# Expert phase start-up: unit 0 peeled out of the pair loop on TensorE and ScalarE, its gather interleaved with its gate/up products, pair loop re-indexed

A Trainium2 kernel in raw Bass, reviewed for correctness before it was run.

## The reference

~~~python
import jax, jax.numpy as jnp
from jax import lax
import numpy as np
D_MODEL = 2048
BATCH = 1
SEQ = 512
DEPTH = 1
CONV_GROUPS = 8
CONV_WIDTH = D_MODEL // 2
CONV_K = 3
SGU_GROUPS = 8
SGU_WIDTH = D_MODEL // 2
SGU_GROUP_DIM = SGU_WIDTH // SGU_GROUPS
CHUNK = 128
N_BRANCH = 2
BRANCH_WIDTH = CONV_WIDTH
D_IN = 3 * CONV_WIDTH + 2 * SGU_WIDTH + N_BRANCH * D_MODEL
N_EXPERT_GROUPS = 4
EXPERTS_PER_GROUP = 8
N_EXPERTS = N_EXPERT_GROUPS * EXPERTS_PER_GROUP
TOP_K = 2
D_EXPERT = D_MODEL // 4
MOE_BLOCK = 128
EPS = 1e-6
kernel_name = "hybrid_conv_sgu_hmoe_block"
def rmsnorm(x, g):
    xf = x.astype(jnp.float32)
    y = xf * lax.rsqrt(jnp.mean(xf * xf, axis=-1, keepdims=True) + EPS)
    return (y * g.astype(jnp.float32)).astype(x.dtype)
def layernorm(x, g, b):
    xf = x.astype(jnp.float32)
    mu = jnp.mean(xf, axis=-1, keepdims=True)
    xc = xf - mu
    var = jnp.mean(xc * xc, axis=-1, keepdims=True)
    y = xc * lax.rsqrt(var + EPS)
    return (y * g.astype(jnp.float32) + b.astype(jnp.float32)).astype(x.dtype)
def hybrid_mixer(xn, w_in, b_gate, conv_w, ln_v_g, ln_v_b, sgu_w, sgu_b, w_branch, w_out):
    bsz, s, _ = xn.shape
    proj = xn @ w_in
    c_pre, b_post, xa, z, gates = jnp.split(
        proj, [CONV_WIDTH, 2 * CONV_WIDTH, 3 * CONV_WIDTH, 3 * CONV_WIDTH + 2 * SGU_WIDTH], axis=-1)
    xc = c_pre * xa
    xp = jnp.pad(xc, ((0, 0), (CONV_K - 1, 0), (0, 0)))
    conv = conv_w[0] * xp[:, 0:s]
    for k in range(1, CONV_K):
        conv = conv + conv_w[k] * xp[:, k:k + s]
    y_a = b_post * conv
    z = jax.nn.gelu(z)
    u, v = jnp.split(z, 2, axis=-1)
    v = layernorm(v, ln_v_g, ln_v_b)
    v = v.reshape(bsz, s // CHUNK, CHUNK, SGU_GROUPS, SGU_GROUP_DIM)
    causal = jnp.tril(jnp.ones((CHUNK, CHUNK), dtype=bool))
    ws = jnp.where(causal[None], sgu_w, jnp.zeros_like(sgu_w))
    mixed = jnp.einsum('gts,bnsgc->bntgc', ws, v) + sgu_b.T[:, :, None]
    y_b = u * mixed.reshape(bsz, s, SGU_WIDTH)
    branches = jnp.stack([y_a, y_b], axis=2)
    br = jnp.einsum('bsrw,rwd->bsrd', branches, w_branch)
    g = jax.nn.sigmoid(gates + b_gate).reshape(bsz, s, N_BRANCH, D_MODEL)
    merged = jnp.sum(g * br, axis=2)
    return merged @ w_out
def hier_moe(xn, router_g, router_g_b, router_e, router_e_b, w_gate, w_up, w_down):
    bsz, s, d = xn.shape
    n = bsz * s
    xt = xn.reshape(n, d)
    g_logits = (xt @ router_g + router_g_b).astype(jnp.float32)
    g_prob = jax.nn.softmax(g_logits, axis=-1)
    g_idx = jnp.argmax(g_logits, axis=-1)
    g_w = jnp.take_along_axis(g_prob, g_idx[:, None], axis=1)[:, 0]
    e_logits = (xt @ router_e + router_e_b).astype(jnp.float32).reshape(n, N_EXPERT_GROUPS, EXPERTS_PER_GROUP)
    e_sel = jnp.take_along_axis(e_logits, g_idx[:, None, None], axis=1)[:, 0]
    e_prob = jax.nn.softmax(e_sel, axis=-1)
    top_w, top_i = lax.top_k(e_prob, TOP_K)
    top_w = top_w / jnp.sum(top_w, axis=-1, keepdims=True)
    expert_id = (g_idx[:, None] * EXPERTS_PER_GROUP + top_i).astype(jnp.int32)
    weight = (g_w[:, None] * top_w).astype(xt.dtype)
    a = n * TOP_K
    flat_e = expert_id.reshape(a)
    flat_tok = jnp.repeat(jnp.arange(n, dtype=jnp.int32), TOP_K)
    flat_w = weight.reshape(a)
    order = jnp.argsort(flat_e)
    sorted_e = flat_e[order]
    counts = jnp.bincount(flat_e, length=N_EXPERTS).astype(jnp.int32)
    start = jnp.cumsum(counts) - counts
    padded = (counts + MOE_BLOCK - 1) // MOE_BLOCK * MOE_BLOCK
    pad_end = jnp.cumsum(padded)
    pad_start = pad_end - padded
    rank = jnp.arange(a, dtype=jnp.int32) - start[sorted_e]
    dest = pad_start[sorted_e] + rank
    p = -(-a // MOE_BLOCK) * MOE_BLOCK + N_EXPERTS * MOE_BLOCK
    buf_tok = jnp.zeros((p,), jnp.int32).at[dest].set(flat_tok[order])
    buf_w = jnp.zeros((p,), xt.dtype).at[dest].set(flat_w[order])
    n_blocks = p // MOE_BLOCK
    block_e = jnp.minimum(
        jnp.searchsorted(pad_end, jnp.arange(n_blocks, dtype=jnp.int32) * MOE_BLOCK, side='right'),
        N_EXPERTS - 1)
    xb = xt[buf_tok].reshape(n_blocks, MOE_BLOCK, d)
    def expert_block(args):
        xblk, e = args
        h = jax.nn.silu(xblk @ w_gate[e]) * (xblk @ w_up[e])
        return h @ w_down[e]
    yb = lax.map(expert_block, (xb, block_e))
    y = jax.ops.segment_sum(yb.reshape(p, d) * buf_w[:, None], buf_tok, num_segments=n)
    return y.reshape(bsz, s, d)
def setup_inputs(seed: int = 0) -> dict:
    key = jax.random.key(seed)
    ks = jax.random.split(key, 24)
    def nrm(k, shape, scale):
        return jax.random.normal(k, shape, jnp.float32) * scale
    d = D_MODEL
    return {
        "x": nrm(ks[0], (BATCH, SEQ, d), 1.0),
        "norm1_g": 1.0 + nrm(ks[1], (DEPTH, d), 0.02),
        "w_in": nrm(ks[2], (DEPTH, d, D_IN), d ** -0.5),
        "b_gate": nrm(ks[3], (DEPTH, N_BRANCH * d), 0.02),
        "conv_w": nrm(ks[4], (DEPTH, CONV_K, CONV_WIDTH), CONV_K ** -0.5),
        "ln_v_g": 1.0 + nrm(ks[5], (DEPTH, SGU_WIDTH), 0.02),
        "ln_v_b": nrm(ks[6], (DEPTH, SGU_WIDTH), 0.02),
        "sgu_w": nrm(ks[7], (DEPTH, SGU_GROUPS, CHUNK, CHUNK), CHUNK ** -0.5),
        "sgu_b": 1.0 + nrm(ks[8], (DEPTH, SGU_GROUPS, CHUNK), 0.02),
        "w_branch": nrm(ks[9], (DEPTH, N_BRANCH, BRANCH_WIDTH, d), BRANCH_WIDTH ** -0.5),
        "w_out": nrm(ks[10], (DEPTH, d, d), d ** -0.5),
        "norm2_g": 1.0 + nrm(ks[11], (DEPTH, d), 0.02),
        "router_g": nrm(ks[12], (DEPTH, d, N_EXPERT_GROUPS), d ** -0.5),
        "router_g_b": nrm(ks[13], (DEPTH, N_EXPERT_GROUPS), 0.01),
        "router_e": nrm(ks[14], (DEPTH, d, N_EXPERTS), d ** -0.5),
        "router_e_b": nrm(ks[15], (DEPTH, N_EXPERTS), 0.01),
        "w_gate": nrm(ks[16], (DEPTH, N_EXPERTS, d, D_EXPERT), d ** -0.5),
        "w_up": nrm(ks[17], (DEPTH, N_EXPERTS, d, D_EXPERT), d ** -0.5),
        "w_down": nrm(ks[18], (DEPTH, N_EXPERTS, D_EXPERT, d), D_EXPERT ** -0.5),
        "final_g": 1.0 + nrm(ks[19], (d,), 0.02),
    }
def reference(x, norm1_g, w_in, b_gate, conv_w, ln_v_g, ln_v_b, sgu_w, sgu_b, w_branch, w_out,
              norm2_g, router_g, router_g_b, router_e, router_e_b, w_gate, w_up, w_down, final_g):
    h = x
    for l in range(DEPTH):
        h = h + hybrid_mixer(rmsnorm(h, norm1_g[l]), w_in[l], b_gate[l], conv_w[l], ln_v_g[l], ln_v_b[l],
                             sgu_w[l], sgu_b[l], w_branch[l], w_out[l])
        h = h + hier_moe(rmsnorm(h, norm2_g[l]), router_g[l], router_g_b[l], router_e[l], router_e_b[l],
                         w_gate[l], w_up[l], w_down[l])
    return rmsnorm(h, final_g)
_drawn_inputs = setup_inputs
def setup_inputs(seed=0):
    import zlib
    import numpy as np
    out = dict(_drawn_inputs(seed))
    spreads = {}
    factors = {'b_gate': 3.573,
     'ln_v_g': 18.981,
     'ln_v_b': 21.524,
     'sgu_b': 14.431,
     'router_g_b': 17.749,
     'router_e_b': 22.021,
     'final_g': 8.479,
     'norm2_g': 4.738}
    for name, (base, spread) in spreads.items():
        noise = np.random.default_rng([zlib.crc32(name.encode()), seed]).standard_normal(out[name].shape)
        drawn = base * np.exp(spread * noise) if base else spread * noise
        out[name] = __import__('jax').numpy.asarray(drawn.astype(out[name].dtype))
    for name, factor in factors.items():
        out[name] = (out[name] * factor).astype(out[name].dtype)
    return out
~~~

## The kernel before

This version passed the check below.

Parts that the change does not touch are left out, as marked.

~~~python
from contextlib import ExitStack
import concourse.bass as bass
from concourse import mybir
P = 128
F32 = mybir.dt.float32
F32R = mybir.dt.float32r
BF16 = mybir.dt.bfloat16
I32 = mybir.dt.int32
ALU = mybir.AluOpType
ACT = mybir.ActivationFunctionType
AX = mybir.AxisListType.X
EPS = 1e-6
CB = 512
CK = 2
RAW_SLOTS = 4
SPLIT_SLOTS = 2
EK = 4
TILE = 32
CAP = 2 * TILE
MAX_OVER = 16
RING = 8
def hybrid_block(nc, x, norm1_g, mixer_w, b_gate, conv_w, ln_v_g, ln_v_b, sgu_w, sgu_b,
                 norm2_g, router_w, router_b, expert_w, final_g, consts, out):
    _, N, D = x.shape
    W = ln_v_g.shape[1]
    G = sgu_w.shape[1]
    KT, NT, WT = D // P, N // P, W // P
    KC, WC = KT // CK, WT // CK
    DB, WB = D // CB, W // CB
    MB = CB // P
    assert NT == 4 and MB == 4 and sgu_w.shape[2] == P
    EG = 4
    E = router_w.shape[2] - EG
    EPG = E // EG
    PAIRS = E // 2
    PER = P // E
    assert TILE + PER * P >= N and 2 * N // (CAP + 1) < MAX_OVER and 4 * TILE == P
    KX = D // (EK * P)
    DX = D // CB
    LX = 2 * KX + DX
    USED = LX
    assert 2 * LX % RING == 0 and EK * P == CB and MB == EK
    x_v = x[0].rearrange("(m p) d -> p m d", p=P)
    out_v = out[0].rearrange("(m p) d -> p m d", p=P)
    Q_V = 0
    Q_CONV = Q_V + WB * KC
    Q_U = Q_CONV + WB * 3 * KC
    Q_MERGE = Q_U + WB * KC
    Q_OUT = Q_MERGE + DB * 2 * (KC + WC)
    Q_END = Q_OUT + DB * KC
    with ExitStack() as ctx:
        def sb(name, shape, dt=F32):
            return ctx.enter_context(nc.sbuf_tensor(name, shape, dt))
        def sem(name):
            return ctx.enter_context(nc.semaphore(name))
        const = sb("const", [P, consts.shape[1]])
        ident = const[:, 0:P]
        place = [4 * P]
        def const_part(n):
            place[0] += n
            return const[:, place[0] - n:place[0]]
        iota_c, iota_u, desc_g, desc_e, key_row, key_col, cand_t = (
            const_part(n) for n in (E, MAX_OVER, EG, EPG, E, 1, 1))
        wide = const[:, P:4 * P]
        constb = sb("constb", [P, 3, P], BF16)
        before, ones, cand_e = (constb[:, k] for k in range(3))
        pos = sb("pos", [P, NT, E])
        w32 = sb("w32", [P, NT, E])
        pc, wc = sb("pc", [P, NT, 4]), sb("wc", [P, NT, 3])
        order, shared_e = sb("order", [1, E], I32), sb("shared_e", [1, PAIRS], I32)
        shared_b, shared_r = sb("shared_b", [1, PAIRS], I32), sb("shared_r", [P, PAIRS])
        wsl = sb("wsl", [P, 1])
        over_n, over_e = sb("over_n", [1, 1], I32), sb("over_e", [1, MAX_OVER], I32)
        over_r = sb("over_r", [P, MAX_OVER])
        bgate = sb("bgate", [P, 2 * KT])
        convw = sb("convw", [P, 3, WT])
        sumsq, sumsq2 = sb("sumsq", [P, NT]), sb("sumsq2", [P, NT])
        warm = sb("warm", [P, 4])
        rstd = sb("rstd", [P, NT])
        var = sb("var", [P, NT])
        rvar = sb("rvar", [P, NT])
        bnst = sb("bnst", [P, NT, 2, 6])
        bnag = sb("bnag", [P, NT, 2])
        BASE = 24544
        assert nc.sbuf_base <= BASE, nc.sbuf_base
        def at(name, shape, dt, kib):
            return nc.alloc_sbuf_tensor_at(name, shape, dt, offset=BASE + int(kib * 1024))
        xh, xl = at("xh", [P, KT, N], F32R, 0), at("xl", [P, KT, N], F32R, 32)
        mh, ml = at("mh", [P, KT, N], F32R, 0), at("ml", [P, KT, N], F32R, 32)
        yah, yal = at("yah", [P, WT, N], F32R, 64), at("yal", [P, WT, N], F32R, 80)
        ybh, ybl = at("ybh", [P, WT, N], F32R, 96), at("ybl", [P, WT, N], F32R, 112)
        xnat = at("xnat", [P, NT, D], F32, 64)
        g1bc = at("g1bc", [P, D], F32, 96)
        wsraw = at("wsraw", [P, G, P], F32, 104)
        cbuf = at("cbuf", [P, MB, N], F32, 96)
        xc = at("xc", [P, MB, N + 2], F32, 104)
        lng, lnb = at("lng", [P, W], F32, 116), at("lnb", [P, W], F32, 120)
# ... lines 98 to 106 left out
        sg = at("sg", [P, MB, N], F32, 192)
        ring = at("ring", [P, RING, EK, CB], F32, 96)
        xn = at("xn", [P, NT, D], F32, 160)
        g2bc = at("g2bc", [P, D], F32, 40)
# ... lines 111 to 113 left out
        hh, sl = at("hh", [P, CB], F32, 56), at("sl", [P, CB], F32, 58)
        ht = at("ht", [P, EK, P], F32, 60)
        selb = at("selb", [P, NT, P], BF16, 62)
        self_ = at("self_", [P, NT, P], F32, 160)
# ... lines 118 to 121 left out
        def rt(name, shape, dt=F32):
# ... lines 123 to 126 left out
            place[0] += (n + 31) // 32 * 32
            assert place[0] <= 200 * 1024 - 64
            return t
        rw = rt("rw", [P, KT, EG + E])
# ... lines 131 to 151 left out
        unit_ofb, full_ofb = rt("unit_ofb", [P, E], BF16), rt("full_ofb", [P, E], BF16)
        orderf, flags = rt("orderf", [P, PAIRS, 2]), rt("flags", [P, PAIRS])
        sharedf, notflag = rt("sharedf", [P, PAIRS]), rt("notflag", [P, PAIRS])
        unit_rb = rt("unit_rb", [P, MAX_OVER], BF16)
        over_nf = rt("over_nf", [P, 1])
        ps = ctx.enter_context(nc.psum_tensor("ps", [P, 8, CB], F32))
# ... lines 158 to 181 left out
        mask_ready, rank_done, active_ready, prefix_done, unit_ready, table_done, table_ready = (
            sem(n) for n in ("mask_ready", "rank_done", "active_ready", "prefix_done", "unit_ready", "table_done",
                             "table_ready"))
        order_ready, order_done, pairs_ready = sem("order_ready"), sem("order_done"), sem("pairs_ready")
        ring_in = [sem(f"ring_in{s}") for s in range(RING)]
        sel_ready, gat_done, xg_done, seltr_done, selt_done = (
            sem(n) for n in ("sel_ready", "gat_done", "xg_done", "seltr_done", "selt_done"))
        used, silu_done, h_done, htr_done, ht_ready = (
            sem(n) for n in ("used", "silu_done", "h_done", "htr_done", "ht_ready"))
# ... lines 191 to 195 left out
        CREDITS = ((set_free[0], 1), (set_free[1], 1), (u_used, 1), (mrg_sum, 1), (sg_ready, 1), (h_ready[0], 1),
                   (h_ready[1], 1), (xg_done, 2), (y_split, 2), (add_done, NT), (cb_done, 5), (h_done, 1))
        block = ctx.enter_context(nc.Block())
        N_SMALL = 5
        @block.sync
        def _(sp):
# ... lines 202 to 228 left out
            for i in range(lead, tail):
                out_chunks(i)
                for c in (2 * (i - lead), 2 * (i - lead) + 1):
                    expert_chunk((c % 2) * LX + c // 2, c)
            with sp.Fori(tail, Q_END // RAW_SLOTS) as i:
                out_chunks(i)
            sp.wait_ge(pe_chunk, Q_END)
            sp.dma_start(g2bc[:], norm2_g.partition_broadcast(P).rearrange("p o d -> p (o d)")).then_inc(g2_in, 16)
            def unit_chunks(u, first, last, expert):
                for c in range(first, last):
                    sp.wait_ge(used, u * USED + (c // 2 - RING // 2 + 1))
                    expert_chunk(expert(c % 2) * LX + c // 2, c % RING)
            def experts(u):
                return [sp.value_load(order[0:1, bass.ds(u * 2 + ab, 1)], min_val=0, max_val=E - 1) for ab in range(2)]
            sp.wait_ge(pairs_ready, 1)
            with sp.Fori(0, PAIRS - 1) as u:
                e = experts(u)
                unit_chunks(u, RING, 2 * LX, lambda ab: e[ab])
                e = experts(u + 1)
                unit_chunks(u + 1, 0, RING, lambda ab: e[ab])
            e = [sp.value_load(order[0:1, E - 2 + ab:E - 1 + ab], min_val=0, max_val=E - 1) for ab in range(2)]
            for c in range(RING, 2 * LX):
                sp.wait_ge(used, (PAIRS - 1) * USED + c // 2 - RING // 2 + 1)
                expert_chunk(e[c % 2] * LX + c // 2, c % RING)
            sp.wait_ge(sel_ready, 1)
            sp.dma_start(fgbc[:], final_g.partition_broadcast(P).rearrange("p o d -> p (o d)")).then_inc(fg_in, 16)
            sp.wait_ge(table_ready, 1)
            n_over = sp.value_load(over_n[0:1, 0:1], min_val=0, max_val=MAX_OVER - 1)
            with sp.If(n_over > 0):
                with sp.Fori(0, MAX_OVER - 1) as i:
                    with sp.If(i < n_over):
                        e = sp.value_load(over_e[0:1, bass.ds(i, 1)], min_val=0, max_val=E - 1)
                        for l in range(LX):
                            sp.wait_ge(used, (i + PAIRS) * USED + (l - RING // 2 + 1))
                            expert_chunk(e * LX + l, 2 * l % RING)
            for m in range(NT):
                sp.wait_ge(out_ready, m + 1)
# ... lines 266 to 288 left out
        def _(act):
# ... lines 290 to 302 left out
            def turned(m):
                for kc in range(KT // 4):
                    t = m * (KT // 4) + kc
                    act.wait_ge(tr_done, t + 1)
                    nc.scalar.activation(xh[:, 4 * kc:4 * kc + 4, m * P:(m + 1) * P],
                                         ps[:, 4 + t % 4].rearrange("p (k n) -> p k n", k=4), ACT.Copy).then_inc(tr_hi, 1)
            def hi(q, c):
# ... lines 310 to 366 left out
                    for m in range(MB):
                        nc.scalar.activation(sg[:, m], ps[:, m], ACT.Sigmoid,
                                             bias=bgate[:, bass.ds(i * MB + r * KT + m, 1)]).then_inc(sg_ready, 1)
                    for c in range(WC):
                        hi_at(i, Q_MERGE, 2 * (KC + WC), q + KC + 2 + c)
            with act.Fori(0, DB - 1) as i:
                for c in range(KC):
                    hi_at(i, Q_OUT, KC, 2 + c)
            for c in range(2, KC):
                hi(Q_OUT + (DB - 1) * KC, c)
            act.wait_ge(m_ready, KT)
            act.dma_start(rw[:], router_w).then_inc(router_in, 16)
            act.dma_start(rb[:], router_b.partition_broadcast(P).rearrange("p o d -> p (o d)")).then_inc(router_in, 16)
            preload(ACT.Sqrt, 2)
            for m in range(NT):
                act.wait_ge(h_ready[1], NT * (DB // 2 - 1) + 1)
                act.wait_ge(h_ready[0], NT * (DB // 2) + 1)
                square(m, h[:, m, 0:D - CB], sumsq, NT + m + 1)
            for m in range(NT):
                act.wait_ge(h_ready[1], NT * (DB // 2 - 1) + m + 2)
                square(m, h[:, m, D - CB:D], sumsq2, 2 * NT + m + 1)
            root(slice(0, NT), NT + 2)
            for m in range(NT):
                for kc in range(KT // 4):
                    t = m * (KT // 4) + kc
                    act.wait_ge(xt_done, t + 1)
                    if m >= 2:
                        act.wait_ge(logit_done, m - 1)
                    nc.scalar.activation(xt[:, m % 2, 4 * kc:4 * kc + 4], ps[:, 4 + t % 4].rearrange("p (k n) -> p k n", k=4),
                                         ACT.Copy).then_inc(xt_ready, 1)
                nc.scalar.activation(xb[:, 0, m], xn[:, m], ACT.Copy).then_inc(xb0_ready, 1)
            preload(ACT.Exp, 3)
            act.wait_ge(gsh_ready, 1)
            nc.scalar.activation(gexp[:], gsh[:], ACT.Exp).then_inc(gexp_ready, 1)
            act.wait_ge(esh_ready, 1)
            nc.scalar.activation(eexp[:], esh[:], ACT.Exp).then_inc(eexp_ready, 1)
            act.wait_ge(xr_last, 1)
            nc.scalar.activation(xb[:, 1, NT - 1], xn[:, NT - 1], ACT.Copy).then_inc(xb1_last, 1)
            def gathered(u, p):
                for kc in range(KT // 4):
                    act.wait_ge(gat_done, u * (KT // 4) + (kc + 1))
                    nc.scalar.activation(xg[p][:, 4 * kc:4 * kc + 4], ps[:, 6 + kc % 2].rearrange("p (k n) -> p k n", k=4),
                                         ACT.Copy).then_inc(xg_done, 1)
            def silu(u):
                act.wait_ge(used, u * USED + (2 * KX - 1))
                act.wait_ge(h_done, u + 1)
                nc.scalar.activation(sl[:], ps[:, 0], ACT.Silu).then_inc(silu_done, 1)
            def high_y(u):
                for c in range(DX):
                    act.wait_ge(used, u * USED + (2 * KX + c + 1))
                    act.wait_ge(cb_done, u * 4 * NT + (NT * c - NT + 5 if c else 1))
                    nc.scalar.activation(yh[:, c % 2], ps[:, 2 + c % 2], ACT.Copy).then_inc(yh_done, 1)
            def first_products(u):
                act.wait_ge(used, u * USED + 1)
            gathered(0, 0)
            with act.Fori(0, PAIRS // 2 - 1) as w:
                for p in range(2):
                    u = w * 2 + p
                    first_products(u)
                    gathered(u + 1, 1 - p)
                    silu(u)
                    high_y(u)
            first_products(PAIRS - 2)
            gathered(PAIRS - 1, 1)
            silu(PAIRS - 2)
            high_y(PAIRS - 2)
            silu(PAIRS - 1)
            high_y(PAIRS - 1)
            act.wait_ge(table_ready, 1)
            n_over = act.value_load(over_n[0:1, 0:1], min_val=0, max_val=MAX_OVER - 1)
            with act.If(n_over > 0):
                with act.Fori(0, MAX_OVER - 1) as i:
                    with act.If(i < n_over):
                        gathered(i + PAIRS, 0)
                        silu(i + PAIRS)
                        high_y(i + PAIRS)
            act.wait_ge(moe_done, 1)
            for m in range(NT):
                square(m, h[:, m], sumsq, 3 * NT + m + 1)
                if m % 2 == 1:
                    root(slice(m - 1, m + 1), NT + 2 + (m + 1) // 2)
        @block.tensor
        def _(pe):
            pe.wait_ge(const_in, 16)
            for t in range(NT * KT // 4):
                m, kc = t // (KT // 4), t % (KT // 4)
                pe.wait_ge(xn_ready, m + 1)
                if t >= 4:
                    pe.wait_ge(tr_lo, t - 3)
                for j in range(4):
                    k = 4 * kc + j
                    last = nc.tensor.transpose(ps[:, 4 + t % 4, j * P:(j + 1) * P], xnat[:, m, k * P:(k + 1) * P], ident)
                last.then_inc(tr_done, 1)
            pe.wait_ge(ws_masked, 1)
            pe.wait_ge(sq_done, NT)
            for g in range(G):
                last = nc.tensor.transpose(ps[:, g // 4, (g % 4) * P:(g % 4 + 1) * P], wsraw[:, g], ident)
            last.then_inc(wst_tr, 1)
            pe.wait_ge(wst_ready, 1)
            pe.wait_ge(tr_lo, NT * KT // 4)
            def channel_block(ah, al, kts, base, q):
                for c in range(kts // CK):
                    pe.wait_ge(lo_done, q + c + 1)
                    for j in range(CK):
                        k = c * CK + j
                        for m in range(MB):
                            o = ps[:, base + m]
                            whi = wh[:, c % SPLIT_SLOTS, j, m * P:(m + 1) * P]
                            wlo = wl[:, c % SPLIT_SLOTS, j, m * P:(m + 1) * P]
                            nc.tensor.matmul(o, whi, ah[:, k], start=(k == 0), stop=False)
                            nc.tensor.matmul(o, whi, al[:, k], start=False, stop=False)
                            last = nc.tensor.matmul(o, wlo, ah[:, k], start=False, stop=(k == kts - 1))
                    last.then_inc(pe_chunk, 1)
            def token_block(ah, al, base, q, ready=None):
                for c in range(KC):
                    pe.wait_ge(lo_done, q + c + 1)
                    for j in range(CK):
                        k = c * CK + j
                        if ready is not None:
                            pe.wait_ge(ready, k + 1)
                        for m in range(NT):
# ... lines 488 to 505 left out
            for i in range(WB):
                pe.wait_ge(v_ready, NT)
                pe.wait_ge(set_free[1], WB + i + 1)
                for m in range(MB):
                    g = i * MB + m
                    for n in range(NT):
                        last = nc.tensor.matmul(ps[:, 4 + m, n * P:(n + 1) * P], v[:, n, g * P:(g + 1) * P],
                                                wst[:, g], start=True, stop=True)
                last.then_inc(mixed_done, 1)
                if i == 0:
# ... lines 516 to 536 left out
            for m in range(NT):
                for kc in range(KT // 4):
                    t = m * (KT // 4) + kc
                    pe.wait_ge(xn2_ready, m + 1)
                    if t >= 4:
# ... lines 542 to 544 left out
                    for j in range(4):
                        k = 4 * kc + j
                        last = nc.tensor.transpose(ps[:, 4 + t % 4, j * P:(j + 1) * P], xn[:, m, k * P:(k + 1) * P], ident)
                    last.then_inc(xt_done, 1)
# ... lines 549 to 558 left out
            for n in range(NT):
                for b in range(n + 1):
                    nc.tensor.matmul(ps[:, 4, n * E:(n + 1) * E], before if b == n else ones, m32b[:, b],
                                     start=(b == 0), stop=(b == n))
            nc.tensor.matmul(ps[:, 5, 0:1], m128[:].rearrange("p e t -> p (e t)"), ones[:, 0:1], start=True, stop=True)
            nc.tensor.matmul(ps[:, 6, 0:E], ones, msumb[:], start=True, stop=True).then_inc(rank_done, 1)
            pe.wait_ge(order_ready, 1)
            nc.tensor.matmul(ps[:, 7, 0:E], cand_e, unit_ofb[:], start=True, stop=True)
            nc.tensor.matmul(ps[:, 7, E:2 * E], ones, full_ofb[:], start=True, stop=True).then_inc(order_done, 1)
            def further_units():
                pe.wait_ge(active_ready, 1)
                nc.tensor.matmul(ps[:, 5, 2:3], before, activeb[:], start=True, stop=True).then_inc(prefix_done, 1)
                pe.wait_ge(unit_ready, 1)
                for k, (t, what) in enumerate(((cand_e, unit_ohb), (ones, unit_rb), (ones, unit_ohb))):
                    last = nc.tensor.matmul(ps[:, 4, k * MAX_OVER:(k + 1) * MAX_OVER], t, what[:], start=True, stop=True)
                last.then_inc(table_done, 1)
                pe.wait_ge(table_ready, 1)
            SHARED, SECOND, FIRST = slice(0, TILE), slice(TILE, 2 * TILE), slice(CAP, 2 * CAP)
            def pair_product(bank, lhs, l, j, s, first, end):
                a = 2 * l % RING
                for tile, w in ((FIRST, ring[:, a, j]), (SHARED, ring[:, bass.ds(s + a, 1), j].rearrange("p o n -> p (o n)")),
                                (SECOND, ring[:, a + 1, j])):
                    last = nc.tensor.matmul(ps[tile, bank], lhs[:, tile], w, start=first, stop=end, skip_group_check=True)
                return last
            def gather(u, first, last_kc):
                for kc in range(first, last_kc):
                    pe.wait_ge(sel_ready, u + 1)
                    pe.wait_ge(xg_done, u * (KT // 4) + (kc + 1))
                    for j in range(4):
                        k = 4 * kc + j
                        for n in range(NT):
                            for b in range(3):
                                last = nc.tensor.matmul(ps[:, 6 + kc % 2, j * P:(j + 1) * P], xb[:, b, n, k * P:(k + 1) * P],
                                                        selb[:, n], start=(n == 0 and b == 0), stop=(n == NT - 1 and b == 2))
                    last.then_inc(gat_done, 1)
            def added(u):
                pe.wait_ge(add_done, u * (DX * NT) + NT)
            def turn_selection(u):
                added(u)
                pe.wait_ge(xg_done, (u + 1) * (KT // 4) + 2)
                for n in range(NT):
                    nc.tensor.transpose(ps[:, 6, n * P:(n + 1) * P], self_[:, n], ident)
# ... lines 601 to 603 left out
            def landed(u, c):
                pe.wait_ge(ring_in[c % RING], u * (2 * LX // RING * 16) + (c // RING + 1) * 16)
            def gate_up(u, p, l, s=None):
                landed(u, 2 * l)
                if s is not None:
                    landed(u, 2 * l + 1)
                kc = l // 2
                for j in range(EK):
                    first, end = kc == 0 and j == 0, kc == KX - 1 and j == EK - 1
                    if s is not None:
                        last = pair_product(l % 2, xg[p][:, EK * kc + j], l, j, s, first, end)
                    else:
                        last = nc.tensor.matmul(ps[:, l % 2], xg[p][:, EK * kc + j], ring[:, 2 * l % RING, j],
                                                start=first, stop=end)
                last.then_inc(used, 1)
            def turn_hidden(u):
                pe.wait_ge(h_done, u + 2)
                for j in range(EK):
                    last = nc.tensor.transpose(ps[:, 0, j * P:(j + 1) * P], hh[:, j * P:(j + 1) * P], ident)
                last.then_inc(htr_done, 1)
                pe.wait_ge(ht_ready, u + 1)
            def down(u, c, s=None):
                l = 2 * KX + c
                landed(u, 2 * l)
                if s is not None:
                    landed(u, 2 * l + 1)
                pe.wait_ge(y_split, u * DX + (c + 1))
                for j in range(EK):
                    if s is not None:
                        last = pair_product(2 + c % 2, ht[:, j], l, j, s, j == 0, j == EK - 1)
                    else:
                        last = nc.tensor.matmul(ps[:, 2 + c % 2], ht[:, j], ring[:, 2 * l % RING, j],
                                                start=(j == 0), stop=(j == EK - 1))
                last.then_inc(used, 1)
            def combine(u, c):
                pe.wait_ge(y_split, u * DX + (c + 3))
                for n in range(NT):
                    pe.wait_ge(add_done, u * (DX * NT) + (c * NT + n + 1))
                    nc.tensor.matmul(ps[:, 4 + n], selt[:, n], yh[:, c % 2], start=True, stop=False)
                    nc.tensor.matmul(ps[:, 4 + n], selt[:, n], yl[:, c % 2], start=False, stop=True).then_inc(cb_done, 1)
            def back(u, gathered, s=None):
                pe.wait_ge(selt_done, u + 1)
                down(u, 0, s)
                pe.wait_ge(xg_done, gathered * (KT // 4) + 2)
                for c in range(1, DX):
                    down(u, c, s)
                    combine(u, c - 1)
                combine(u, DX - 1)
            def pair_unit(u, p, more):
                s = pe.value_load(shared_b[0:1, bass.ds(u, 1)], min_val=0, max_val=1)
                gate_up(u, p, 0, s)
                turn_selection(u)
                gate_up(u, p, 1, s)
                for l in range(2, 2 * KX):
                    gate_up(u, p, l, s)
                    if more and l < 2 + KT // 4:
                        pe.wait_ge(selt_done, u + 1)
                        gather(u + 1, l - 2, l - 1)
                turn_hidden(u)
                back(u, u + 2 if more else u + 1, s)
            pe.wait_ge(xb0_ready, NT)
            pe.wait_ge(xb1_ready, NT - 1)
            pe.wait_ge(xb1_last, 1)
            pe.wait_ge(xb2_ready, NT)
            gather(0, 0, KT // 4)
            further_units()
            with pe.Fori(0, PAIRS // 2 - 1) as w:
                for p in range(2):
                    pair_unit(w * 2 + p, p, more=True)
            pair_unit(PAIRS - 2, 0, more=True)
            pair_unit(PAIRS - 1, 1, more=False)
            n_over = pe.value_load(over_n[0:1, 0:1], min_val=0, max_val=MAX_OVER - 1)
            with pe.If(n_over > 0):
                with pe.Fori(0, MAX_OVER - 1) as i:
                    with pe.If(i < n_over):
                        u = i + PAIRS
                        added(u)
                        gather(u, 0, KT // 4)
                        turn_selection(u)
                        for l in range(2 * KX):
                            gate_up(u, 0, l)
                        turn_hidden(u)
                        back(u, u + 1)
        @block.vector
        def _(dve):
            for s, credit in CREDITS:
                dve.sem_inc(s, credit)
            nc.vector.memset(warm[:], 1.0).then_inc(warm_ready, 1)
            step = [0]
            def link(ins):
                step[0] += 1
                ins.then_inc(dve_step, 1)
                dve.wait_ge(dve_step, step[0])
            def finish_root(m, n, link=link):
                nc.vector.reciprocal(rvar[:, m], var[:, m]).then_inc(rvar_ready, 1)
                dve.wait_ge(root_done, n)
                link(nc.vector.tensor_tensor(rvar[:, m], rstd[:, m], rstd[:, m], ALU.mult))
                link(nc.vector.tensor_tensor(rvar[:, m], rvar[:, m], var[:, m], ALU.mult))
                link(nc.vector.tensor_scalar(rvar[:, m], rvar[:, m], -0.5, 1.5, ALU.mult, ALU.add))
                link(nc.vector.tensor_tensor(rstd[:, m], rstd[:, m], rvar[:, m], ALU.mult))
            def norm(m, squares_done, n, link=link):
                dve.wait_ge(sq_done, squares_done)
                link(nc.vector.tensor_scalar(var[:, m], sumsq[:, m], 1.0 / D, EPS, ALU.mult, ALU.add))
                finish_root(m, n, link)
            def turned_low(m):
                for kc in range(KT // 4):
                    t = m * (KT // 4) + kc
                    dve.wait_ge(tr_hi, t + 1)
                    dst = slice(4 * kc, 4 * kc + 4), slice(m * P, (m + 1) * P)
                    nc.vector.tensor_tensor(xl[:, dst[0], dst[1]], ps[:, 4 + t % 4].rearrange("p (k n) -> p k n", k=4),
                                            xh[:, dst[0], dst[1]].bitcast(F32), ALU.subtract).then_inc(tr_lo, 1)
            dve.wait_ge(const_in, 16)
            nc.vector.tensor_copy(constb[:].rearrange("p a b -> p (a b)"), wide).then_inc(constb_ready, 1)
            for m in range(NT):
                norm(slice(m, m + 1), m + 1, m + 1)
                dve.wait_ge(g1_in, 16)
                nc.vector.scalar_tensor_tensor(out=xnat[:, m], in0=xnat[:, m], scalar=rstd[:, m:m + 1], in1=g1bc[:],
                                               op0=ALU.mult, op1=ALU.mult).then_inc(xn_ready, 1)
                if m >= 1:
                    turned_low(m - 1)
            turned_low(NT - 1)
            dve.wait_ge(wst_tr, 1)
            nc.vector.tensor_copy(wst[:].rearrange("p g t -> p (g t)"), ps[:, 0:2].rearrange("p a b -> p (a b)")
                                  ).then_inc(wst_ready, 1)
            for m in range(NT):
# ... lines 729 to 748 left out
            CONV_STEPS = 4
# ... lines 750 to 783 left out
            SGU_STEPS = 1
# ... lines 785 to 902 left out
            link(nc.vector.tensor_reduce(rank[:], ahead[:], AX, ALU.add))
            nc.vector.tensor_scalar(is_first[:], rank[:], PAIRS - 0.5, None, ALU.is_lt)
            nc.vector.tensor_scalar(spot[:], rank[:], -2.0, 2.0 * E - 1, ALU.mult, ALU.add)
            link(nc.vector.tensor_scalar(spot2[:], rank[:], 4.0, 1.0 - 2 * E, ALU.mult, ALU.add))
# ... lines 907 to 921 left out
            link(nc.vector.tensor_tensor(sharedf[:].unsqueeze(2), sharedf[:].unsqueeze(2), orderf[:, :, 1:2], ALU.add))
            nc.vector.tensor_copy(shared_b[:], notflag[0:1])
            nc.vector.tensor_copy(shared_e[:], sharedf[0:1]).then_inc(pairs_ready, 1)
            dve.wait_ge(pairs_ready, 1)
            def select(chain):
                chain(nc.vector.tensor_tensor(self_[:].rearrange("p n (h c) -> p n h c", h=4),
# ... lines 928 to 930 left out
            SEL_STEPS = 2
            def select_pair(u, chain):
                first, second = (dve.value_load(order[0:1, bass.ds(u * 2 + ab, 1)], min_val=0, max_val=E - 1)
                                 for ab in range(2))
                shared = dve.value_load(shared_e[0:1, bass.ds(u, 1)], min_val=0, max_val=E - 1)
                nc.vector.tensor_scalar(pc[:, :, 0:1], pos[:, :, bass.ds(shared, 1)], shared_r[:, bass.ds(u, 1)], None, ALU.subtract)
                nc.vector.tensor_copy(pc[:, :, 1:2], pos[:, :, bass.ds(second, 1)])
# ... lines 938 to 945 left out
            link(nc.vector.tensor_tensor(by_unit[:].rearrange("p (u b) -> p u b", b=2),
                                         unit_of[:].rearrange("p (u b) -> p u b", b=2),
                                         flags[:].unsqueeze(2).to_broadcast([P, PAIRS, 2]), ALU.mult))
            nc.vector.tensor_scalar(spot[:], is_first[:], 2.0 * TILE, -float(TILE), ALU.mult, ALU.add)
            link(nc.vector.tensor_reduce(own_flag[:], by_unit[:], AX, ALU.add))
# ... lines 951 to 965 left out
            def take_selection(u):
# ... lines 967 to 969 left out
                nc.vector.tensor_copy(wsl[TILE:CAP], ps[TILE:CAP, 7, 1:2])
                nc.vector.tensor_copy(wsl[CAP:], ps[CAP:, 7, 2:3]).then_inc(selt_done, 1)
            def hidden(u):
                dve.wait_ge(silu_done, u + 1)
                dve.wait_ge(used, u * USED + 2 * KX)
                dve.wait_ge(selt_done, u + 1)
                nc.vector.scalar_tensor_tensor(out=hh[:], in0=ps[:, 1], scalar=wsl[:], in1=sl[:], op0=ALU.mult,
                                               op1=ALU.mult).then_inc(h_done, 1)
# ... lines 978 to 984 left out
            def add(u, c):
                for n in range(NT):
                    dve.wait_ge(cb_done, u * (DX * NT) + (c * NT + n + 6))
                    hs = h[:, n, c * CB:(c + 1) * CB]
                    nc.vector.tensor_tensor(hs, hs, ps[:, 4 + n], ALU.add).then_inc(add_done, 1)
            def back(u):
                hidden(u)
                take_hidden(u)
# ... lines 993 to 996 left out
                add(u, DX - 1)
            with dve.Fori(0, PAIRS - 1) as u:
                take_selection(u)
                select_pair(u + 1, chain_in(u, SEL_STEPS, step[0]))
                back(u)
            step[0] += (PAIRS - 1) * SEL_STEPS
            def select_over(i, chain):
                e = dve.value_load(over_e[0:1, bass.ds(i, 1)], min_val=0, max_val=E - 1)
                for k in range(3):
                    nc.vector.tensor_copy(wc[:, :, k:k + 1], w32[:, :, bass.ds(e, 1)])
# ... lines 1007 to 1010 left out
                select(chain)
            take_selection(PAIRS - 1)
            select_over(0, link)
            back(PAIRS - 1)
            n_over = dve.value_load(over_n[0:1, 0:1], min_val=0, max_val=MAX_OVER - 1)
            OVER_STEPS = 3
            with dve.If(n_over > 0):
                with dve.Fori(0, MAX_OVER - 1) as i:
                    with dve.If(i < n_over):
                        u = i + PAIRS
                        take_selection(u)
                        select_over(i + 1, chain_in(i, OVER_STEPS, step[0]))
                        back(u)
            dve.wait_ge(add_done, n_over * (DX * NT) + (PAIRS * DX * NT + NT))
            nc.vector.memset(prefix[:], 0.0).then_inc(moe_done, 1)
            step_end = sem("step_end")
# ... lines 1027 to 1037 left out
def mixer_stream(w_in, w_branch, w_out):
    import numpy as np
    D, W = w_in.shape[0], w_branch.shape[1]
# ... lines 1041 to 1060 left out
def expert_stream(w_gate, w_up, w_down):
    import numpy as np
    E, D, F = w_gate.shape
    KC, DC = D // (EK * P), D // CB
    stream = np.empty((E, 2 * KC + DC, P, EK, CB), w_gate.dtype)
    stream[:, 0:2 * KC:2] = w_gate.reshape(E, KC, EK, P, F).transpose(0, 1, 3, 2, 4)
    stream[:, 1:2 * KC:2] = w_up.reshape(E, KC, EK, P, F).transpose(0, 1, 3, 2, 4)
    stream[:, 2 * KC:] = w_down.reshape(E, EK, P, DC, CB).transpose(0, 3, 2, 1, 4)
    return stream.reshape(E * (2 * KC + DC), P, EK * CB)
def shape_constants(EG, E):
    import numpy as np
# ... lines 1072 to 1075 left out
    parts = [np.eye(P), c[:, None] < c[None, :], np.ones((P, P)),
             np.repeat(c[:, None] // per, P, axis=1),
             np.tile(np.arange(E), (P, 1)), np.tile(np.arange(MAX_OVER), (P, 1)),
             np.tile(np.arange(EG, 0, -1), (P, 1)), np.tile(np.arange(E // EG, 0, -1), (P, 1)),
             np.tile(key, (P, 1)), key[c // per][:, None],
             CAP + P * (c[:, None] % per)]
    return np.concatenate(parts, axis=1).astype(np.float32)
def kernel(x, norm1_g, w_in, b_gate, conv_w, ln_v_g, ln_v_b, sgu_w, sgu_b, w_branch, w_out,
# ... lines 1084 to 1087 left out
    from concourse.bass_utils import run_bass_kernel_spmd as _run
    assert w_in.shape[0] == 1
    D = x.shape[2]
    laid = {
# ... lines 1092 to 1106 left out
    for name, a in laid.items():
        a = _np.ascontiguousarray(a)
        arrays[f"in_{name}_dram"] = a
        args.append(nc.dram_tensor(f"in_{name}_dram", a.shape, _mybir.dt.from_np(a.dtype), kind="ExternalInput").ap())
    args.append(nc.dram_tensor("out_0_dram", x.shape, _mybir.dt.from_np(_np.dtype('float32')), kind="ExternalOutput").ap())
# ... lines 1112 to 1115 left out
~~~

## The change

The first expert pair no longer waits for its whole gather and for the overflow tables before its first products. Each quarter of the gather is followed at once by the gate and up products that use it, and the overflow-table matmuls slot in after the first quarter. Unit 1 is then gathered while unit 0's hidden values are being formed. The steady loop runs units 1 to 14 on both engines, and the last unit stays outside it.

~~~diff
--- before.py
+++ after.py
@@ -38,9 +38,9 @@
     KX = D // (EK * P)
     DX = D // CB
     LX = 2 * KX + DX
     USED = LX
-    assert 2 * LX % RING == 0 and EK * P == CB and MB == EK
+    assert 2 * LX % RING == 0 and PAIRS % 2 == 0 and KX == KT // 4 and EK * P == CB and MB == EK
     x_v = x[0].rearrange("(m p) d -> p m d", p=P)
     out_v = out[0].rearrange("(m p) d -> p m d", p=P)
     Q_V = 0
     Q_CONV = Q_V + WB * KC
@@ -418,19 +418,18 @@
                     nc.scalar.activation(yh[:, c % 2], ps[:, 2 + c % 2], ACT.Copy).then_inc(yh_done, 1)
             def first_products(u):
                 act.wait_ge(used, u * USED + 1)
             gathered(0, 0)
+            silu(0)
+            gathered(1, 1)
+            high_y(0)
             with act.Fori(0, PAIRS // 2 - 1) as w:
-                for p in range(2):
-                    u = w * 2 + p
+                for q in (1, 2):
+                    u = w * 2 + q
                     first_products(u)
-                    gathered(u + 1, 1 - p)
+                    gathered(u + 1, 1 - q % 2)
                     silu(u)
                     high_y(u)
-            first_products(PAIRS - 2)
-            gathered(PAIRS - 1, 1)
-            silu(PAIRS - 2)
-            high_y(PAIRS - 2)
             silu(PAIRS - 1)
             high_y(PAIRS - 1)
             act.wait_ge(table_ready, 1)
             n_over = act.value_load(over_n[0:1, 0:1], min_val=0, max_val=MAX_OVER - 1)
@@ -664,14 +663,26 @@
             pe.wait_ge(xb0_ready, NT)
             pe.wait_ge(xb1_ready, NT - 1)
             pe.wait_ge(xb1_last, 1)
             pe.wait_ge(xb2_ready, NT)
-            gather(0, 0, KT // 4)
-            further_units()
+            pe.wait_ge(pairs_ready, 1)
+            s0 = pe.value_load(shared_b[0:1, 0:1], min_val=0, max_val=1)
+            for kc in range(KX):
+                gather(0, kc, kc + 1)
+                pe.wait_ge(xg_done, kc + 3)
+                if kc == KX - 1:
+                    turn_selection(0)
+                for l in (2 * kc, 2 * kc + 1):
+                    gate_up(0, 0, l, s0)
+                if kc == 0:
+                    further_units()
+            pe.wait_ge(selt_done, 1)
+            gather(1, 0, KT // 4)
+            turn_hidden(0)
+            back(0, 2, s0)
             with pe.Fori(0, PAIRS // 2 - 1) as w:
-                for p in range(2):
-                    pair_unit(w * 2 + p, p, more=True)
-            pair_unit(PAIRS - 2, 0, more=True)
+                for q in (1, 2):
+                    pair_unit(w * 2 + q, q % 2, more=True)
             pair_unit(PAIRS - 1, 1, more=False)
             n_over = pe.value_load(over_n[0:1, 0:1], min_val=0, max_val=MAX_OVER - 1)
             with pe.If(n_over > 0):
                 with pe.Fori(0, MAX_OVER - 1) as i:
~~~

## The check

The check is the build for the chip, then a run in the instruction-level simulator with its race detector on. The run must end, and the outputs must be finite and agree with the reference within bounds. The ways it can end:

A. it passes
B. a data race: two accesses to the same memory (SBUF, PSUM or DRAM) that nothing orders, a PSUM bank conflict among them
C. a semaphore race: a wait that different increments can meet, or an increment or clear that is not ordered with a wait and can change what the wait sees
D. deadlock or hang: instructions wait on each other for ever, whether the build finds the cycle, the simulator stops, or the run times out
E. NaN or inf turns up in an output or on the way
F. wrong values: finite, but they differ from the reference by more than the check allows
G. a read of memory that was never written or still holds another tile's data, or an access out of bounds
H. the build refuses the kernel: no space, an operand or instruction that the hardware rules do not allow, or a check of the builder such as low-precision accumulation
I. the chip stops the program with an error

## The review, before the run

Numbers: `PAIRS`=16, `KT // 4`=`KX`=4, `USED`=12, `RING`=8. Both parts of the new assert hold.

**Trip coverage.** `Fori(0, PAIRS // 2 - 1)` runs w=0..6, as the old tail of units 14 and 15 shows. With q in (1, 2), u runs 1..14, with 0 and 15 outside. TensorE passes `q % 2`, so odd units read `xg[1]` and even units `xg[0]`. ScalarE fills `xg[1 - q % 2]` for u+1, which agrees. Safe.

**xg_done.** The credit is 2. `gather(0, kc, kc + 1)` waits for kc+1. The new `pe.wait_ge(xg_done, kc + 3)` needs kc+1 evacuations, which is the slice `gate_up` reads for l=2kc and 2kc+1. ScalarE meets it from `gathered(0, 0)` without needing anything later from TensorE. At kc=3 the value is 6, which is what `turn_selection(0)` asks. `back(0, 2, s0)` waits for 10, which is 2+8, reached after `gathered(1, 1)`.

**ScalarE order.** `silu(0)` needs `used` 7, reached by l=6, before TensorE starts `gather(1, ...)`. `gathered(1, 1)` then serves that gather; its kc=2 wait of 7 needs one evacuation. `high_y(0)` follows. TensorE issues in the same order, so there is no cycle. Dropping `first_products(0)` is covered by `silu(0)`'s stronger wait.

**further_units in the middle.** TensorE blocks there after two `used` increments. The visible DVE path after `sel_ready` is table arithmetic plus `prefix_done` and `table_done`, both given inside `further_units`. It needs no later gather. The matmuls use banks 4 and 5, the open gate/up groups banks 0 and 1, and gathers 6 and 7. No start flag clears another group.

**Banks 0 and 1 written before `table_ready`.** This is new. The last matmul results in them (out-projection, and router logits if they sit there) are read by DVE before it can build `sel_ready`. `gather(0, 0, 1)` waits on that first.

**Banks 6 and 7.** `turn_selection(0)` writes after all four evacuations. DVE's reads end with `.then_inc(selt_done, 1)`, and `pe.wait_ge(selt_done, 1)` stands before `gather(1, ...)`. Combines into banks 4 to 7 follow the wait for 10 and `table_ready`.

**Selection buffers.** DVE rewrites `selb` and `self_` for unit 1 only after `take_selection(0)`. `turn_selection(0)` is behind every `gather(0)` in TensorE order and also behind `table_ready`, so late DVE writes of unit 0's weights stay ordered.

**shared_b.** It is now read after `pairs_ready` instead of `table_ready`. The copy into `shared_b` directly precedes the copy into `shared_e` that carries the increment, on the same in-order engine. `selt` and `wsl` rely on the same pattern with `selt_done`. Values are 0 or 1, so `s0 + a` stays within 0..7.

**Ring.** Chunks 0..7 are preloaded, enough for l=0..3. Chunk 8 needs `used` 1 and `pairs_ready`. Chunks 16 and 17 for `down(0, 0)` need `used` 5. The earlier refill touches only `ring` bytes already consumed. Totals per unit stay at 12.

**Hidden path.** `turn_hidden(0)` waits for `h_done` 2, so `silu(0)` has read bank 0 and `hidden` has read bank 1. DVE reaches `hidden(0)` after `take_selection(0)` and `select_pair(1)`, neither of which needs `turn_hidden`.

**Overflow tail.** After unit 15 the counts equal the old ones: `xg_done` 66, `used` 192.

**Numerics.** Products and accumulation order per element are unchanged. Only interleaving between banks differs.

**Least trusted place.** `further_units()` between two quarters of the unit 0 gather. It relies on omitted DVE lines neither waiting for the full gather nor, after `prefix_done`, overwriting what `gather(0, 1..3)` still reads. The visible lines show only small table tiles there, with `select_over` much later.

Chances: A 89%, B 4%, C 1%, D 3%, E 0.5%, F 1%, G 0.5%, H 1%, I 0%.

Forecast: A

## The result

The version passed the check.

## An earlier try

An earlier version of this change read memory that it had not written, or went out of bounds:

~~~text
RuntimeError: Attempt to read data for sbuf tensor shared_b (id: 14) accessed memory that's uninitialized
~~~

From that version to this one:

~~~diff
--- before.py
+++ after.py
@@ -658,18 +658,19 @@
                     if more and l < 2 + KT // 4:
                         pe.wait_ge(selt_done, u + 1)
                         gather(u + 1, l - 2, l - 1)
                 turn_hidden(u)
                 back(u, u + 2 if more else u + 1, s)
             pe.wait_ge(xb0_ready, NT)
             pe.wait_ge(xb1_ready, NT - 1)
             pe.wait_ge(xb1_last, 1)
             pe.wait_ge(xb2_ready, NT)
+            pe.wait_ge(pairs_ready, 1)
             s0 = pe.value_load(shared_b[0:1, 0:1], min_val=0, max_val=1)
             for kc in range(KX):
                 gather(0, kc, kc + 1)
                 pe.wait_ge(xg_done, kc + 3)
                 if kc == KX - 1:
                     turn_selection(0)
                 for l in (2 * kc, 2 * kc + 1):
                     gate_up(0, 0, l, s0)
                 if kc == 0:
~~~

## Which parts matter

Each of these was run through the same check:

- the change without its part at lines 42 to 42 (from `assert 2 * LX % RING == 0 and EK * P == CB and MB == EK`) of the kernel before: passed the check
- the change without its part at lines 422 to 432 (from `with act.Fori(0, PAIRS // 2 - 1) as w:`) of the kernel before: passed the check
- the change without its part at lines 668 to 673 (from `gather(0, 0, KT // 4)`) of the kernel before: deadlocked ("DeadlockException: Deadlock detected! / simulate(): machine quiescent with 40 timeline(s) still parked — deadlock: /   core 0 I-1695: parked on SemWait { wait: SyncWait { sync_type: semaphore, id: 183, ant_name: Some("used"), wait_mode: sem_ge_imm, wait_value: Some(7), wait_reg: None }, receive_overhead_ns: 4 }")

## Why

The change holds, as far as the printed code shows, because the orders it still needs are kept either by a wait written out in the new order or by one that was already there. Three places carry the risk.

**The early read of `shared_b`.** Before the change, TensorE first loaded `shared_b` in `pair_unit`. That came after `further_units()`, whose last line is `pe.wait_ge(table_ready, 1)`. The new code loads `s0` before any gather and before the tables. None of the four `xb` waits above it covers a write by VectorE to `shared_b`.

The earlier try lacked only `pe.wait_ge(pairs_ready, 1)` and stopped on an uninitialised read of `shared_b`. With that line the version passes. VectorE writes `shared_b` one instruction before the copy into `shared_e` that carries the `pairs_ready` increment.

**The order of `silu(0)` and the gather of unit 1.** ScalarE now runs `gathered(0, 0)`, `silu(0)`, `gathered(1, 1)`. `silu(0)` needs `used` 7, because 2 * `KX` - 1 is 7. The new TensorE code issues all eight `gate_up(0, 0, l, s0)` calls before `gather(1, 0, KT // 4)`, so `used` reaches 8 without any evacuation of unit 1.

The run that kept the old TensorE part shows what the other order does. There `pair_unit` calls `gather(u + 1, l - 2, l - 1)` after each product from l=2 to l=5. At l=4, `used` stands at 5. The gather call then has kc=2 and waits for `xg_done` 4 + 3 = 7, while the credit of 2 and unit 0's four evacuations give 6.

The seventh must come from `gathered(1, 1)`, which stands behind `silu(0)` in ScalarE's program. `silu(0)` waits for the `gate_up` calls at l=5 and l=6, which stand behind that gather in TensorE's program. The tool's parked wait on `used` with value 7 fits this count.

The reverse mix passed. With the old ScalarE part, ScalarE evacuates unit 1 before `silu(0)`. The new TensorE code can finish that gather first and only then waits in `turn_hidden(0)`. So the TensorE reorder is what makes the new ScalarE order possible. The new ScalarE order is not needed for correctness; by the code, it lets `silu(0)` start earlier.

**Each quarter read as soon as it is gathered.** On `xg_done`, `gather(0, kc, kc + 1)` itself waits only for kc + 1, which with the credit of 2 does not cover the slice just gathered. `pe.wait_ge(xg_done, kc + 3)` means kc + 1 evacuations, exactly the slice that l = 2kc and 2kc + 1 read. A wait one lower would let the products read a slice not yet copied (not run). At kc=3 the value 6 also covers the wait inside `turn_selection(0)`.

**Banks and trips.** Gate/up use banks 0 and 1, gathers use 6 and 7, and the tables use 4 and 5, so the gathers and the tables start no group in a bank where gate/up groups are open. `pe.wait_ge(selt_done, 1)` stands before unit 1's gather takes banks 6 and 7 back from the turned selection. The loop runs w=0 to 6 with q of 1 and 2, so u covers 1 to 14. `q % 2` on TensorE matches `1 - q % 2` on ScalarE one unit ahead.

The assert changes nothing at these sizes: `PAIRS` is 16, `KX` and `KT // 4` are both 4, and the run without it passed.

**Not settled.** Most of the VectorE lines between the first selection and the tables are left out. That `further_units()` can sit after the first quarter is shown by the passing run, not by readable code. No run moved that call alone, and no run removed the `xg_done` or `selt_done` waits alone.

## On a chip

The `pairs_ready` increment sits on the copy into `shared_e`, so the now earlier load of `shared_b` rests on VectorE having landed the copy before it. The Trainium skill's VectorE page reports that the DRAIN after an operation is no data-visibility fence for the next VectorE operation; it does not measure this case of a second reader behind a later instruction's semaphore. Nothing shown runs it on a chip.

## The review in hindsight

The forecast of A was right, and two steps decided it. "`silu(0)` needs `used` 7, reached by l=6, before TensorE starts `gather(1, ...)`" is the relation that the run with the old TensorE part breaks, and that run parks on this wait and this value.

"It is now read after `pairs_ready` instead of `table_ready`" names the line whose absence stopped the earlier try. The review went on to check that the increment really follows the write of `shared_b`.

The place given least trust, `further_units()` between two quarters, caused no failure in any run shown. The caution was reasonable, since most of the VectorE lines it depends on are left out.

## What to carry to other kernels

When the first trip of a pipelined loop is peeled and reordered, list every value it now reads earlier and find the wait that used to stand in front of it; here the old load of `shared_b` stood behind the `sel_ready` wait in `gather(0, ...)` and the `table_ready` wait, and the earlier try, which loaded it before both, read it unwritten. When one engine moves a consumer ahead of an evacuation, count the credits on the other engine's interleaved order: two credits let two gathers through, and the third closed a cycle with the `used` wait. Test the two engines' halves in both mixes on paper, because one mix can be safe and the other a deadlock.
